# A change to a kernel

A Trainium2 kernel in raw Bass. Each change is traced through the code before it is run; then its result is given, and at the end why.

## The inputs

From the reference program:

~~~python
D_MODEL = 1024
BATCH = 1
SEQ = 256
DEPTH = 2
N_A_LAYERS = DEPTH // 2
N_B_LAYERS = DEPTH - N_A_LAYERS
POOL_WINDOWS = (2, 4, 8, 16)
N_POOL_GROUPS = len(POOL_WINDOWS)
POOL_GROUP = D_MODEL // N_POOL_GROUPS
N_HEADS = 16
QK_NOPE_DIM = 128
QK_ROPE_DIM = 64
QK_DIM = QK_NOPE_DIM + QK_ROPE_DIM
V_DIM = 128
Q_LORA_RANK = 256
KV_LORA_RANK = 128
ROPE_THETA = 10000.0
Q_BLOCK = 128
D_FF = 2816
RMS_EPS = 1e-6
N_EVEN = (DEPTH + 1) // 2
N_ODD = DEPTH // 2
N_NORMS = 6
D_FF_2 = ((8 * D_MODEL // 3 + 127) // 128) * 128
FFN_RES = 0.5
SB_HEADS = 8
SB_HEAD_DIM = 64
SB_WIDTH = SB_HEADS * SB_HEAD_DIM
SB_BLOCK = 128
CONV_CH = D_MODEL // 2
CONV_WIDTH = 31
EVEN_IN = 3 * SB_WIDTH + 2 * CONV_CH
EVEN_OUT = SB_WIDTH + CONV_CH
GLA_HEADS = 4
GLA_KEY = D_MODEL // 2
GLA_VAL = D_MODEL
GLA_DK = GLA_KEY // GLA_HEADS
GLA_DV = GLA_VAL // GLA_HEADS
GATE_RANK = 16
GATE_TAU = 16.0
GLA_CHUNK = 64
ODD_IN = 2 * GLA_KEY + 2 * GLA_VAL + GATE_RANK
NORM_EPS = 1e-6
def setup_inputs(seed=0):
    out = dict(first_inputs(seed))
    for name, value in second_inputs(seed + 1).items():
        if name != "x":
            out[name + "_2"] = value
    return out
def setup_inputs(seed=0):
    import zlib
    import numpy as np
    out = dict(_drawn_inputs(seed))
    spreads = {}
    factors = {'ffn_pre_norm': 2.786,
     'ffn_post_norm': 3.488,
     'kv_in_norm': 7.073,
     'ckv_norm': 7.119,
     'q_lora_norm': 8.0,
     'conv_ln_b_2': 3.471,
     'gla_b_gate_2': 8.0}
    for name, (base, spread) in spreads.items():
        noise = np.random.default_rng([zlib.crc32(name.encode()), seed]).standard_normal(out[name].shape)
        drawn = base * np.exp(spread * noise) if base else spread * noise
        out[name] = __import__('jax').numpy.asarray(drawn.astype(out[name].dtype))
    for name, factor in factors.items():
        out[name] = (out[name] * factor).astype(out[name].dtype)
    return out
~~~

## The kernel

This version passes the check below. Parts that the changes do not touch are left out, as marked.

~~~python
import concourse.bass as bass
from concourse import mybir
from contextlib import ExitStack
P = 128
TOKENS, D, F = 256, 1024, 2816
TT = TOKENS // P
KD = D // P
NF = F // P
HEADS, ROPE, NOPE = 16, 64, 128
GROUP = 4
SB_PAIRS = 4
CONV_W, CONV_TILES = 31, 4
# ... lines 13 to 15 left out
ROWS_LEFT = NF - 2 * PAIRS
# ... lines 17 to 20 left out
STAGES = (("ffn", 0), ("pool", 0), ("ffn", 1), ("kv", 0), ("ffn", 2), ("mla", 0), ("ffn", 3), ("final", 0),
          ("ffn", 4), ("hyb", 0), ("ffn", 5), ("ffn", 6), ("gla", 0), ("ffn", 7))
A_TILES = {"ffn": NF, "pool": 1, "kv": 2, "mla": 13, "final": 0, "hyb": 14, "gla": 16}
B_TILES = {"ffn": NF, "mla": 4, "gla": 1}
PRE_GAINS = ("ffn0", "pool", "ffn1", "kv", "ffn2", "mla", "ffn3", "ffn4", "hyb", "ffn5", "ffn6", "gla", "ffn7")
COL = {name: KD * i for i, name in enumerate(PRE_GAINS)}
# ... lines 27 to 33 left out
ROW_USERS = ("pool", "final", "ffn4", "hyb", "ffn5", "ffn6", "gla", "ffn7")
def stage_plan(stages):
    plan, at = [], dict(a=0, b=0, update=0, norm=0, square=0, xt=0, ffn=0, row=0, y=0, scaled=0, deferred=0, turned=0,
                        halves=0)
    for kind, i in stages:
        name = kind + str(i) if kind == "ffn" else kind
        second = kind in ("hyb", "gla") or (kind == "ffn" and i >= 4)
        reuse = bool(plan) and plan[-1]["kind"] == "kv"
        late = kind == "ffn" and not reuse
        raw = late or kind in ("mla", "gla")
        mixers = [p["kind"] for p in plan if p["kind"] != "final"]
        ahead = bool(mixers) and mixers[-1] == "ffn"
        before = plan[-1] if plan else None
        crossed = bool(before) and before["second"] and raw
        early = raw and bool(before) and not crossed and before["kind"] in ("ffn", "mla")
        opened = late and bool(plan)
# ... lines 50 to 55 left out
        if kind == "mla":
            s["norm"] = plan[0]["norm"]
        s["norm_mid"] = at["norm"] + rooted
        s["gates"] = NF * at["deferred"] + at["ffn"] - at["deferred"]
# ... lines 60 to 62 left out
        plan.append(s)
        at["a"] += A_TILES[kind]
# ... lines 65 to 67 left out
        at["xt"] += kind != "final" and not reuse
        at["turned"] += kind != "final" and not reuse
# ... lines 70 to 72 left out
        at["y"] += kind not in ("kv", "final")
        at["scaled"] += 0 if kind == "final" or reuse or raw else 3 if kind in SCALED else 2
        at["deferred"] += late
        at["halves"] += halved or kind == "gla"
    return plan, at
def build(nc, wa, wb, x, cols_in, rows_in, ident_in, trig_in, pool_in, penal_in, sb_in, gla_in, gate_in, taps_in,
# ... lines 79 to 81 left out
    plan, total = stage_plan(stages)
    NA, NB, NORMS = total["a"], total["b"], total["norm"] + 2
    kinds = [s["kind"] for s in plan]
    ctx = ExitStack()
    with ctx:
# ... lines 87 to 232 left out
        a_hi, a_lo, a_free = sem("a_hi"), sem("a_lo"), sem("a_free")
# ... lines 234 to 284 left out
        def pair_bank(p):
            return Y[:, p, :]
        def p_bank(i):
            return (Y if i < HEADS - 2 else X)[:, i % 2, :]
        def o_bank(i):
            return (Y if i < HEADS - 2 else X)[:, 2 + i % 2, 0:TOKENS]
        def head_gain(k):
            at = COL["gla_ng"] + k % 2
            return cols[:, at:at + 1]
        def z_bank(i):
            return X[:, i % 4, :]
        def weight_places(s):
            if s["b"] % 2:
                return dict(b21=0, b22=1, b11=2, b12=3), 0
            return dict(b12=0, b11=1, b21=2, b22=3), 512
        def raw_halves(s):
            return tuple(v.rearrange("p a b -> p (a b)")[:, 16:1552] for v in ((xh, xl) if s["reuse"] else (oh2, ol2)))
        def weight_block(s, name):
            at = 512 * weight_places(s)[0][name]
            return rawB_pair[:, at:at + 512]
        def raw_block(s, name):
            places, skip = weight_places(s)
            at = 512 * places[name] - skip
            return tuple(v[:, at:at + 512] for v in raw_halves(s))
        def sum_block(s, name):
            order = ("u3", "u1", "u2", "u4") if s["b"] % 2 else ("u1", "u3", "u2", "u4")
            at = 512 * order.index(name)
            return sum_hi[:, at:at + 512], sum_lo[:, at:at + 512]
        def prod_block(name):
            at = P * ("a11", "a12", "r4", "a22", "r3", "s1", "s2").index(name)
            return prod_hh[:, at:at + P], prod_hl[:, at:at + P]
        def left_tile(s, m):
            if m in (0, 3):
                return tuple(v[:, 0:D] for v in raw_halves(s))
            p = (s["b"] + m) % 2
            return hiB[p], loB[p]
        def pair_bank_of(s, f):
            if f == 1:
                return X[:, 2, :]
            return X[:, 3, :]
        def tap(c, j):
            w = COL["conv_w"] + CONV_W * c + j
            return s_pad[:, c, j:j + TOKENS], cols[:, w:w + 1]
        block = ctx.enter_context(nc.Block())
        def oh(i):
            return xh[:, i, :] if i < 8 else oh2[:, i - 8, :]
        def ol(i):
            return xl[:, i, :] if i < 8 else ol2[:, i - 8, :]
        def loads(n, p):
            return 8 * (n - p) + 16
        def bank_view(tile, *dims):
            names = "abcd"[:len(dims)]
            spec = "p (" + " ".join(names) + ") -> p " + " ".join(names)
            return tile[:, :].rearrange(spec, **dict(zip(names, dims)))
        def wait_y(engine, s, t, half=1):
            engine.wait_ge(y_part, 4 * s["y"] + 2 * t + half + 1)
        def wait_h(engine, s, t, half=1):
            if s["update"] == 0:
                engine.wait_ge(x_loaded[t], 16)
            else:
                place = 2 * half + t if s["crossed"] else 2 * t + half
                engine.wait_ge(h_done, 4 * (s["update"] - 1) + place + 1)
        def wait_h_all(engine, s):
            engine.wait_ge(h_done, 4 * s["update"])
        HALF = [slice(0, 512), slice(512, 1024)]
        HEAD_AFTER = (0, 3, 5, 7)
        @block.sync
        def _(sp):
            def load_A(n, p, first=False):
                if not first:
                    sp.wait_ge(a_lo, n - 1)
                sp.dma_start(rawA[p][:, :], wa[n]).then_inc(a_loaded[p], 16)
            def load_B(n, p, first=False):
                if not first:
                    sp.wait_ge(b_lo, n - 1)
                sp.dma_start(rawB[p], wb[n]).then_inc(b_loaded[p], 16)
            sp.dma_start(ident[:, :], ident_in).then_inc(ident_loaded, 16)
            sp.dma_start(cols[:, 0:KD], cols_in[:, 0:KD]).then_inc(gain_loaded, 16)
            for t in range(TT):
                sp.dma_start(h[:, t, :], x[t]).then_inc(x_loaded[t], 16)
# ... lines 365 to 375 stand in the diff
                    if not a:
                        sp.dma_start(cols[:, KD:NCOL], cols_in[:, KD:NCOL]).then_inc(const_loaded, 16)
                    load_B(b + 1, (b + 1) % 2, first=not a)
                    load_A(a + 2, a % 2)
                    def pair_loads(j):
                        load_A(a + 1 + 2 * j, (a + 1) % 2)
                        load_A(a + 2 + 2 * j, a % 2)
                        sp.wait_ge(w_sum_done, pairs + j)
                        sp.wait_ge(b_lo, b + 2 * j)
                        for p in range(2):
                            sp.dma_start(rawB[(b + p) % 2], wb[b + p + 2 * j]).then_inc(b_loaded[(b + p) % 2], 16)
                    for j in range(1, PAIRS + 1):
# ... lines 388 to 396 stand in the diff
                    for n in range(a + 5, a + 13):
# ... lines 398 to 409 stand in the diff
                sp.wait_ge(h_done, 4 * (total["update"] - 1) + 3 + half)
                sp.dma_start(out[1][:, HALF[half]], h[:, 1, HALF[half]]).then_inc(out_done, 16)
            sp.wait_ge(out_done, 48)
        @block.gpsimd
        def _(pool):
            nc.gpsimd.memset(minus_half[:, :], -0.5).then_inc(half_set, 1)
            nc.gpsimd.memset(flag[:, 0:1], 0.0).then_inc(a_free, 2)
            nc.gpsimd.memset(flag[:, 1:2], 0.0).then_inc(b_free, 2)
            pool.wait_ge(half_set, 1)
            def load_row(r):
                user = [s for s in plan if s["name"] == ROW_USERS[r]]
                if not user:
                    return
                if r >= 2:
                    before = [s for s in plan if s["name"] == ROW_USERS[r - 2]][0]
                    pool.wait_ge(h_done, 4 * before["update"] + 4)
                pool.dma_start(row_gain[r % 2][:, :], rows_in[r:r + 1, :].partition_broadcast(P)
                               ).then_inc(row_loaded[r % 2], 16)
            pending, eps_taken, sums_taken = [], [0], [0]
            for s in plan:
                def power(n):
                    nc.gpsimd.tensor_tensor(rstd[:, n:n + 1], ms_eps[:, n:n + 1], minus_half[:, :],
                                            ALU.pow).then_inc(rstd_done, 1)
                def powers(lo, hi):
                    for n in range(lo, hi):
                        eps_taken[0] += 1
                        pool.wait_ge(eps_done, eps_taken[0])
                        power(n)
                def sum_power(n, square, eps=EPS):
                    sums_taken[0] += 1
                    pool.wait_ge(ms_done, square)
                    nc.gpsimd.tensor_scalar(ms_eps[:, n:n + 1], ms[:, n, 0:1], ms[:, n, 1:2], eps, ALU.add, ALU.add
                                            ).then_inc(sum_eps, 1)
                    pool.wait_ge(sum_eps, sums_taken[0])
                    power(n)
                before_mixer = {"ffn1": ("mla",), "final": ("hyb",), "ffn5": ("gla",)}.get(s["name"], ())
                if s["late"]:
                    n = s["norm"]
                    powers(n, n + 2)
                    if s["second"]:
                        nc.gpsimd.tensor_scalar(half_root[:, :], ms_eps[:, n:n + 2], EPS, None, ALU.mult
                                                ).then_inc(token_factor, 1)
                    else:
                        pool.wait_ge(rstd_done, n + 2)
                        nc.gpsimd.tensor_scalar(half_root[:, :], rstd[:, n:n + 2], 0.5, None, ALU.mult
                                                ).then_inc(token_factor, 1)
                elif not s["reuse"] and s["kind"] != "mla":
                    sum_power(s["norm"], s["square"] + 2)
                    if s["kind"] == "pool" or s["raw"]:
                        sum_power(s["norm"] + 1, s["square"] + 4)
                    else:
                        powers(s["norm"] + 1, s["norm"] + 2)
                if s["a"] == 0:
                    load_row(0)
                    pool.wait_ge(a_hi, 4)
                    if "pool" in kinds:
                        pool.dma_start(pool_c, pool_in).then_inc(phase_loaded["pool"], 16)
                    load_row(1)
                while pending:
                    load_row(pending.pop())
                for k in before_mixer:
                    if k not in kinds:
                        continue
                    pool.wait_ge(h_done, 4 * s["update"])
                    if k == "mla":
                        pool.dma_start(trig, trig_in).then_inc(phase_loaded[k], 16)
                        pool.dma_start(mask_r[:, :], penal_in).then_inc(phase_loaded[k], 16)
                        nc.gpsimd.tensor_copy(ident_r[:, :], ident[:, :]).then_inc(m_set, 1)
                        nc.gpsimd.memset(k_rope.rearrange("p a b -> p (a b)"), 0.0).then_inc(m_set, 1)
                    if k == "hyb":
                        pool.dma_start(s_const, sb_in).then_inc(phase_loaded[k], 16)
                        pool.dma_start(s_taps, taps_in).then_inc(taps_loaded, 16)
                        nc.gpsimd.memset(s_q.rearrange("p a b c -> p (a b c)"), 0.0).then_inc(s_zeroed, 1)
                        pool.wait_ge(phase_loaded[k], 16)
                        nc.gpsimd.tensor_copy(mask_r[:, :], s_pen).then_inc(s_zeroed, 1)
                    if k == "gla":
                        pool.wait_ge(a_hi, s["a"] + 8)
                        pool.dma_start(arena[:, 0:20 * P], gla_in).then_inc(phase_loaded[k], 16)
                        pool.dma_start(g_gate, gate_in).then_inc(phase_loaded[k], 16)
                        nc.gpsimd.memset(g_lr[0:32, :], 1.0).then_inc(g_ones, 1)
# ... lines 490 to 494 left out
                elif s["kind"] == "hyb":
# ... lines 496 to 499 left out
                elif s["kind"] == "gla":
# ... lines 501 to 531 left out
        def _(act):
# ... lines 533 to 537 left out
            def split_A(n, p, part=None):
                if isinstance(n, int) and n >= NA:
                    return
                if part != 1 or isinstance(n, int) and n == 0:
                    act.wait_ge(a_loaded[p], loads(n, p))
                    act.wait_ge(a_free, n + 1)
                    if isinstance(n, int) and plan[1]["kind"] == "pool" and n == plan[1]["a"]:
                        act.wait_ge(pool_weighted, 1)
                cut = slice(0, 2 * D) if part is None else slice(D * part, D * part + D)
                ins = nc.scalar.activation(hiA[p][:, cut], rawA[p][:, cut], ACT.Copy)
                if part != 0:
                    ins.then_inc(a_hi, 1)
                return ins
# ... lines 551 to 603 left out
            def ffn(s):
                a, b, e = s["a"], s["b"], NF * s["ffn"]
                taken = (NF - 1) * s["ffn"]
# ... lines 607 to 616 left out
                elif s["reuse"]:
                    split_A(a + 1, (a + 1) % 2, 0).then_inc(lead_hi, 1)
                    split_A(a + 1, (a + 1) % 2, 1)
                elif a and not s["ahead"]:
# ... lines 621 to 630 left out
                elif s["late"]:
# ... lines 632 to 646 left out
                    act.wait_ge(p_sum_done, pairs + j + 1)
                    act.wait_ge(b_free, b + 2 * j + 2)
                    nc.scalar.activation(prod_hh[:, 0:3 * P], prod[:, 0:3 * P], ACT.Copy).then_inc(p_sum_hi, 1)
                    act.wait_ge(all_sums_psum, pairs + j)
                    nc.scalar.activation(prod_hh[:, 3 * P:7 * P], prod[:, 3 * P:7 * P], ACT.Copy).then_inc(p_sum_hi, 1)
                def left_weights(m):
                    n = b + 2 * PAIRS + m
                    act.wait_ge(b_loaded[n % 2], loads(n, n % 2))
                    if m in (0, 3):
                        act.wait_ge(b_free, (n if m == 0 else n - 2) + 2)
                    else:
                        act.wait_ge(all_sums_psum, pairs + PAIRS)
                    nc.scalar.activation(left_tile(s, m)[0], rawB[n % 2], ACT.Copy).then_inc(b_hi, 1)
                def left_product(m):
                    f, p = 2 * PAIRS + m, m % 2
                    act.wait_ge(prod_done, e + 1 + f)
                    nc.scalar.activation(prod_hh[:, TOKENS * m:TOKENS * m + TOKENS],
                                         prod[:, 512 * p:512 * p + TOKENS], ACT.Copy).then_inc(prod_hi, 1)
                def joint_copy(bank, at):
                    nc.scalar.activation(sums[:, at:at + 512], bank, ACT.Copy).then_inc(joint_copied, 1)
                raw_parts(0)
                def evict(f, p):
                    bank = X[:, 2, :] if isinstance(f, int) and f == 1 else X[:, 3, :]
                    act.wait_ge(up_psum, e + 1 + f)
                    if not isinstance(f, int) or f > 1:
                        act.wait_ge(prod_done, e + f - 1)
                    nc.scalar.activation(act_sh[:, :, p, :], bank.rearrange("p (a b) -> p a b", b=TOKENS), ACT.Copy
                                         ).then_inc(evicted, 1)
                def silu(f, p):
                    if s["late"]:
                        act.wait_ge(gate_scaled, s["gates"] + 1 + f)
                    elif not isinstance(f, int) or f:
                        act.wait_ge(evicted, taken + f)
                    if s["late"] or not isinstance(f, int) or f:
                        nc.scalar.activation(act_s[:, p, :], act_s[:, p, :], ACT.Silu).then_inc(silu_done, 1)
                    else:
                        act.wait_ge(gate_psum, s["ffn"] + 1)
                        nc.scalar.activation(act_s[:, p, :], X[:, 0, 0:TOKENS], ACT.Silu).then_inc(silu_done, 1)
                if a:
                    split_A(a + 2, a % 2, 0)
                if s["late"]:
                    act.wait_ge(root_psum, s["deferred"] + 1)
                    nc.scalar.activation(root, Y[:, 0, 0:TOKENS], ACT.Copy).then_inc(root_done, 1)
                if s["reuse"]:
                    latent_root()
                split_A(a + 2, a % 2, 1 if a else 0)
                silu(0, 0)
                if a == 0:
                    split_A(a + 2, a % 2, 1)
                if s["reuse"]:
                    latent_hi()
                evict(1, 1)
                silu(1, 1)
                split_A(a + 3, (a + 1) % 2)
                with act.Fori(1, PAIRS) as j:
                    product_parts(j - 1)
                    sum_parts(j - 1)
                    evict(2 * j, 0)
                    split_A(a + 2 * j + 2, a % 2)
                    silu(2 * j, 0)
                    raw_parts(j)
                    evict(2 * j + 1, 1)
                    silu(2 * j + 1, 1)
                    split_A(a + 2 * j + 3, (a + 1) % 2)
                f = 2 * PAIRS
                product_parts(PAIRS - 1)
                sum_parts(PAIRS - 1)
                evict(f, 0)
                split_A(a + f + 2, a % 2)
                silu(f, 0)
                left_weights(0)
                left_product(0)
                act.wait_ge(w_sum_lo, pairs + PAIRS)
                joint_copy(X[:, 0, :], 0)
                evict(f + 1, 1)
                silu(f + 1, 1)
                split_A(a + f + 3, (a + 1) % 2)
                act.wait_ge(all_sums_psum, pairs + PAIRS)
                joint_copy(Y[:, 3, :], 1536)
                left_product(1)
# ... lines 727 to 739 stand in the diff
                if s["second"]:
                    norm_out(s)
            def pooling(s):
                norm_in(s)
                xt_hi(s, "pool")
            def latent(s):
                norm_in(s)
                xt_hi(s, "kv", range(6))
                second_hi(s, "ffn2", range(4))
                xt_hi(s, "kv", (6, 7))
                split_A(s["a"] + 2, (s["a"] + 2) % 2, 0).then_inc(lead_hi, 1)
                split_A(s["a"] + 2, (s["a"] + 2) % 2, 1)
                second_hi(s, "ffn2", range(4, KD))
            def latent_square():
                act.wait_ge(kv_psum, 1)
                nc.scalar.activation(kv_sq, Y[:, 2, 0:TOKENS], ACT.Square, scale=P ** -0.5).then_inc(kv_squared, 1)
            def latent_root():
                act.wait_ge(kv_root, 1)
                nc.scalar.activation(kv_r, Y[:, 1, 0:TOKENS], ACT.Copy).then_inc(kv_root_out, 1)
            def latent_hi():
                act.wait_ge(ckv_normed, 1)
                nc.scalar.activation(ckvh[:, :], kv_n, ACT.Copy).then_inc(ckv_hi, 1)
            def mla(s):
                a, b = s["a"], s["b"]
                raw_squares(s, 0)
                warm(ACT.Exp)
                xt_hi(s, "mla")
                split_B(b, b % 2)
                raw_squares(s, 1)
                def values(g):
                    for t in range(TT):
                        act.wait_ge(mproj_psum, 8 * g + 1 + t)
                        nc.scalar.activation(m_v[:, g % 2, t, :], X[:, t, :], ACT.Copy
                                             ).then_inc(mproj_free[t], 1)
                for t in range(TT):
                    act.wait_ge(cq_psum, t + 1)
                    mean_square(s["norm_mid"] + t, Y[:, 2 + t, 0:2 * P], m_p[:, t, 0:2 * P], (2 * P) ** -0.5)
                values(0)
                split_B(b + 1, (b + 1) % 2)
                for k in range(2):
                    act.wait_ge(cq_t, k + 1)
                    nc.scalar.activation(cqh[:, k, :], X[:, 2 + k, 0:TOKENS], ACT.Copy,
                                         scale=cols[:, COL["q_lora"] + k:COL["q_lora"] + k + 1]).then_inc(cq_hi, 1)
                def projections(g, head=None):
                    n = a + 2 + g
                    if g:
                        values(g)
                    for i in range(GROUP):
                        if g and i < 2:
                            exps(head, (i,))
                        if g == 1 and i >= 2:
                            split_A(n, n % 2, i - 2)
                        act.wait_ge(mproj_psum, 8 * g + i + 3)
                        nc.scalar.activation(m_qk[:, g % 2, i, :], X[:, i % 2 if g else i, :], ACT.Copy
                                             ).then_inc(mproj_free[i % 2], 1)
                    if g == 1:
                        split_B(b + g + 1, (b + g + 1) % 2)
                def exps(i, tiles=range(TT)):
                    if tiles[0] == 0:
                        act.wait_ge(mmax_done, i + 1)
                        if i >= 2:
                            act.wait_ge(mp_t, i - 1)
                    for t in tiles:
                        c0, c1 = (0, P) if t == 0 else (P, 384)
                        nc.scalar.activation(m_p[:, i % 2, c0:c1], X[:, 2 + i % 2, c0:c1], ACT.Exp,
                                             bias=m_nmax[:, i, t:t + 1], scale=QK_SCALE,
                                             accum_out=m_sum[:, i, t:t + 1]).then_inc(mexp_done, 1)
                def copy_pt(i):
                    act.wait_ge(mp_t, i + 1)
                    if i >= 2:
                        act.wait_ge(mo_psum, i - 1)
                    nc.scalar.activation(m_pt[:, i % 2, :], p_bank(i)[:, 0:384], ACT.Copy).then_inc(mpt_done, 1)
                def out_hi(i):
                    act.wait_ge(mo_psum, i + 1)
                    nc.scalar.activation(oh(i), o_bank(i), ACT.Copy).then_inc(mo_hi, 1)
                split_A(a + 2, a % 2)
                projections(0)
                for i in range(HEADS):
                    if i >= 2:
                        out_hi(i - 2)
                    if i < 12 and i % 4 == 1:
                        projections(i // 4 + 1, i)
                        copy_pt(i - 1)
                        continue
# ... lines 824 to 1046 left out
            for s in plan:
                if s["kind"] == "final":
# ... lines 1049 to 1052 left out
        def _(dve):
# ... lines 1054 to 1068 left out
            def split_A(n, p):
                if isinstance(n, int) and n >= NA:
                    return
                dve.wait_ge(a_hi, n + 1)
                nc.vector.tensor_tensor(loA[p][:, :], rawA[p][:, :], hiA[p][:, :].bitcast(f32),
                                        ALU.subtract).then_inc(a_lo, 1)
# ... lines 1075 to 1089 left out
            def norm_in(s, dst=None, src=None):
                for t in range(TT):
# ... lines 1092 to 1095 left out
                    if t and s["kind"] in SCALED:
# ... lines 1097 to 1099 left out
                        continue
# ... lines 1101 to 1119 left out
            def weigh_pooling(n):
                gain = row_gain[0].rearrange("p (g r c) -> p g r c", g=4, r=1).broadcast_to([P, 4, 2, 256])
                raw = rawA[n % 2].rearrange("p (g r c) -> p g r c", g=4, r=2)
                dve.wait_ge(row_loaded[0], 16)
                dve.wait_ge(a_loaded[n % 2], loads(n, n % 2))
                nc.vector.tensor_tensor(raw, raw, gain, ALU.mult).then_inc(pool_weighted, 1)
# ... lines 1126 to 1137 left out
            def update(s, factor):
# ... lines 1139 to 1145 left out
                crossed = s is not plan[-1] and plan[plan.index(s) + 1]["crossed"]
# ... lines 1147 to 1168 left out
            def ffn(s):
                a, b, e = s["a"], s["b"], NF * s["ffn"]
                taken = (NF - 1) * s["ffn"]
                if s["reuse"]:
# ... lines 1173 to 1175 left out
                    latent_eps(plan[plan.index(s) - 1])
# ... lines 1177 to 1189 left out
                elif a == 0:
# ... lines 1191 to 1196 left out
                elif not s["reuse"]:
# ... lines 1198 to 1244 left out
                def product_sums(j):
                    dve.wait_ge(prod_done, NF * s["ffn"] + 2 * j + 2)
# ... lines 1247 to 1267 left out
                    n = b + 2 * PAIRS + m
                    high, low = left_tile(s, m)
                    dve.wait_ge(b_hi, n + 1)
                    nc.vector.tensor_tensor(low, rawB[n % 2], high.bitcast(f32), ALU.subtract).then_inc(b_lo, 1)
                def left_product_low(m):
                    p = m % 2
                    dve.wait_ge(prod_hi, ROWS_LEFT * s["ffn"] + m + 1)
                    cut = slice(TOKENS * m, TOKENS * m + TOKENS)
                    nc.vector.tensor_tensor(prod_hl[:, cut], prod[:, 512 * p:512 * p + TOKENS],
                                            prod_hh[:, cut].bitcast(f32), ALU.subtract).then_inc(prod_lo, 1)
                if s["late"]:
                    gate, up = X[:, 0, 0:TOKENS], X[:, 1, 0:TOKENS]
                    if s["opened"]:
                        gate, up = Y[:, 2, 0:TOKENS], Y[:, 3, 0:TOKENS]
                    dve.wait_ge(root_done, s["deferred"] + 1)
                    dve.wait_ge(gate_psum, s["ffn"] + 1)
                    nc.vector.tensor_tensor(act_s[:, 0, :], gate, root, ALU.mult).then_inc(gate_scaled, 1)
                else:
                    dve.wait_ge(up_psum, e + 1)
                    nc.vector.tensor_copy(act_h[:, 0, :], X[:, 1, 0:TOKENS]).then_inc(gate_scaled, 1)
                if s["reuse"]:
                    latent_norm()
                if s["late"]:
                    dve.wait_ge(up_psum, e + 1)
                    product(0, 0, up)
                else:
                    dve.wait_ge(gate_scaled, s["gates"] + 1)
                    product(0, 0)
                if s["reuse"]:
                    latent_lo()
                split_A(a + 2, a % 2)
                outer_sums(0)
                rooted(1, 1)
                third_sum(0)
                product(1, 1)
                product_sums(0)
                fourth_sum(0)
                raw_low(0)
                with dve.Fori(1, PAIRS) as j:
                    product_low(j - 1)
                    split_A(a + 2 * j + 1, (a + 1) % 2)
                    sum_low(j - 1)
                    rooted(2 * j, 0)
                    outer_sums(j)
                    product(2 * j, 0)
                    split_A(a + 2 * j + 2, a % 2)
                    raw_low(j)
                    rooted(2 * j + 1, 1)
                    third_sum(j)
                    product(2 * j + 1, 1)
                    product_sums(j)
                    fourth_sum(j)
                f = 2 * PAIRS
                joints = 5 * s["ffn"]
                product_low(PAIRS - 1)
                split_A(a + f + 1, (a + 1) % 2)
                sum_low(PAIRS - 1)
                rooted(f, 0)
                product(f, 0)
                split_A(a + f + 2, a % 2)
                left_weights_low(0)
                left_product_low(0)
                dve.wait_ge(joint_copied, 2 * s["ffn"] + 1)
                nc.vector.tensor_tensor(Y[:, 0, :], Y[:, 0, :], sums[:, 0:512], ALU.add).then_inc(bank_joined, 1)
                rooted(f + 1, 1)
                product(f + 1, 1)
                split_A(a + f + 3, (a + 1) % 2)
                dve.wait_ge(all_sums_psum, pairs + PAIRS)
                nc.vector.tensor_tensor(sums[:, 512:1024], X[:, 1, :], sums[:, 0:512], ALU.add).then_inc(joint_chain, 1)
                dve.wait_ge(joint_chain, 3 * s["ffn"] + 1)
                nc.vector.tensor_tensor(Y[:, 1, :], Y[:, 1, :], sums[:, 512:1024], ALU.subtract).then_inc(joint_chain, 1)
                nc.vector.tensor_tensor(sums[:, 1024:1536], sums[:, 512:1024], X[:, 2, :], ALU.subtract
                                        ).then_inc(joint_chain, 1)
                dve.wait_ge(joint_copied, 2 * s["ffn"] + 2)
                dve.wait_ge(joint_chain, 3 * s["ffn"] + 2)
                nc.vector.tensor_tensor(Y[:, 1, :], Y[:, 1, :], sums[:, 1536:2048], ALU.add).then_inc(bank_joined, 1)
                dve.wait_ge(joint_chain, 3 * s["ffn"] + 3)
                nc.vector.tensor_tensor(Y[:, 2, :], Y[:, 2, :], sums[:, 1024:1536], ALU.add).then_inc(bank_joined, 1)
                nc.vector.tensor_tensor(Y[:, 3, :], Y[:, 3, :], sums[:, 1024:1536], ALU.subtract).then_inc(bank_joined, 1)
                left_product_low(1)
# ... lines 1348 to 1362 stand in the diff
                norm_in(s, pool_s, pool_m)
                n = s["a"] + 1
                dve.wait_ge(a_hi, n + 1)
                half_A(n, 0)
                xt_lo(s, "pool")
                half_A(n, 1, a_lo)
                update(s, 1.0)
            def final(s):
                gain = wait_row(s)
                for t in range(TT):
                    n = s["norm"] + t
                    if t:
                        add_eps(n, s["square"] + 2 * t + 2)
                    dve.wait_ge(rstd_done, n + 1)
                    for half in range(2):
                        cut = HALF[half]
                        nc.vector.scalar_tensor_tensor(h[:, t, cut], h[:, t, cut], rstd[:, n:n + 1], gain[:, cut],
                                                       ALU.mult, ALU.mult).then_inc(h_done, 1)
            def rotate(out_ap, straight, swapped, tmp, done):
                chain[0] += 2
                nc.vector.tensor_tensor(tmp[:, 0, :], straight, trig[:, 0, :], ALU.mult).then_inc(vec_chain, 1)
                nc.vector.tensor_tensor(tmp[:, 1, :], swapped, trig[:, 1, :], ALU.mult).then_inc(vec_chain, 1)
                dve.wait_ge(vec_chain, chain[0])
                nc.vector.tensor_tensor(out_ap, tmp[:, 0, :], tmp[:, 1, :], ALU.add).then_inc(done, 1)
            def latent(s):
                norm_in(s)
                xt_lo(s, "kv", range(4))
                split_A(s["a"] + 1, (s["a"] + 1) % 2)
                xt_lo(s, "kv", range(4, KD))
                second_lo("ffn2", range(4))
                dve.wait_ge(lead_hi, 1)
                half_A(s["a"] + 2, 0, lead_lo)
                second_lo("ffn2", range(4, KD))
                dve.wait_ge(a_hi, s["a"] + 3)
                half_A(s["a"] + 2, 1, a_lo)
            def latent_turned():
                dve.wait_ge(phase_loaded["mla"], 32)
                dve.wait_ge(kv_psum, 2)
                chain[0] += 2
                nc.vector.tensor_tensor(kv_rot[:, 0, :], Y[:, 3, 0:TOKENS], trig[:, 0, :], ALU.mult).then_inc(vec_chain, 1)
                nc.vector.tensor_tensor(kv_rot[:, 1, :], Y[:, 3, TOKENS:512], trig[:, 1, :], ALU.mult).then_inc(vec_chain, 1)
            def latent_keys():
                dve.wait_ge(vec_chain, chain[0])
                dve.wait_ge(m_set, 2)
                for r in range(2):
                    rows = slice(64 * r, 64 * r + 64)
                    nc.vector.tensor_tensor(k_rope[rows, r, :], kv_rot[rows, 0, :], kv_rot[rows, 1, :], ALU.add
                                            ).then_inc(k_rope_done, 1)
            def latent_eps(s):
                n = s["norm_mid"]
                dve.wait_ge(kv_var, 1)
                nc.vector.tensor_scalar(ms_eps[:, n:n + TT], Y[:, 0, 0:2 * TT:2], EPS, None, ALU.add).then_inc(kv_eps, 1)
            def latent_norm():
                dve.wait_ge(kv_root_out, 1)
                nc.vector.scalar_tensor_tensor(kv_n, Y[:, 2, 0:TOKENS], cols[:, COL["ckv"]:COL["ckv"] + 1], kv_r,
                                               ALU.mult, ALU.mult).then_inc(ckv_normed, 1)
            def latent_lo():
                dve.wait_ge(ckv_normed, 1)
                dve.wait_ge(ckv_hi, 1)
                nc.vector.tensor_tensor(ckvl[:, :], kv_n, ckvh[:, :].bitcast(f32), ALU.subtract).then_inc(ckv_lo, 1)
            def mla(s):
                a, b = s["a"], s["b"]
                xt_lo(s, "mla")
                split_B(b, b % 2)
                for t in range(TT):
                    token = s["norm"] + t
                    dve.wait_ge(ms_done, s["square"] + 2 * t + 2)
                    link(nc.vector.tensor_scalar(ms_eps[:, token:token + 1], ms[:, token, 0:1], ms[:, token, 1:2], EPS,
                                                 ALU.add, ALU.add))
                for t in range(TT):
                    n, token = s["norm_mid"] + t, s["norm"] + t
                    dve.wait_ge(ms_done, s["square_mid"] + t + 1)
                    nc.vector.scalar_tensor_tensor(ms_eps[:, n:n + 1], ms_eps[:, token:token + 1], EPS, ms[:, n, 0:1],
                                                   ALU.mult, ALU.add).then_inc(eps_done, 1)
                for t in range(TT):
                    n = s["norm_mid"] + t
                    dve.wait_ge(rstd_done, n + 1)
                    nc.vector.tensor_scalar(cq_s[:, t, :], Y[:, 2 + t, 0:2 * P], rstd[:, n:n + 1], None, ALU.mult
                                            ).then_inc(cqs_done, 1)
                dve.wait_ge(a_hi, a + 2)
# ... lines 1443 to 1454 left out
                def projections(g):
                    if g == 1:
                        split_A(a + 3, (a + 3) % 2)
                    elif g:
# ... lines 1459 to 1508 left out
            def hyb(s):
# ... lines 1510 to 1514 left out
                def conv(n, tiles):
                    for m in range(n):
# ... lines 1517 to 1525 left out
                        elif taken[c] == 0:
# ... lines 1527 to 1719 left out
            for s in plan:
                {"ffn": ffn, "pool": pooling, "kv": latent, "mla": mla, "final": final, "hyb": hyb,
                 "gla": gla}[s["kind"]](s)
        @block.tensor
        def _(pe):
# ... lines 1725 to 1745 left out
            def transposes(s, t, parts=(0, 1), fill=(0, 0)):
# ... lines 1747 to 1751 left out
                for part in parts:
# ... lines 1753 to 1757 left out
                    for k in (range(0, 3), range(3, KD))[part]:
# ... lines 1759 to 1761 left out
                        elif copied:
# ... lines 1763 to 1769 left out
            def first_transposes(s):
                before = plan[plan.index(s) - 1]["kind"]
# ... lines 1772 to 1780 left out
                if before == "final":
                    transposes(s, 0, (0, 1), (14, 2))
                elif before == "mla":
                    transposes(s, 0, (1,))
                elif not s["early"]:
# ... lines 1786 to 1789 left out
                transposes(s, 1, (0,), (8, 0) if before == "final" else (0, 0))
            def following(s):
                n = plan.index(s) + 1
                if n < len(plan) and plan[n]["early"]:
                    transposes(plan[n], 0, (0,) if s["kind"] == "mla" else (0, 1))
# ... lines 1795 to 1829 left out
            def first_block(s, out_ap, other_ap, done, other_done, between=None):
                n = s["a"]
                for j, dst in enumerate((out_ap, other_ap)):
                    if s["reuse"] and j == 0:
                        pe.wait_ge(lead_lo, 1)
                    elif n:
# ... lines 1836 to 1876 left out
            def ffn(s):
                a, b, e = s["a"], s["b"], NF * s["ffn"]
# ... lines 1879 to 1884 left out
                def latent_roots():
                    n = plan[plan.index(s) - 1]["norm_mid"]
# ... lines 1887 to 1936 left out
                def gate_up(f, p, fresh=False):
                    if fresh and a == 0:
                        pe.wait_ge(head_lo, 4)
                    elif fresh:
# ... lines 1941 to 1943 left out
                    if not fresh:
                        pe.wait_ge(evicted, (NF - 1) * s["ffn"] + f - 1)
# ... lines 1946 to 2022 left out
                pe.wait_ge(b_lo, b + NF - 1)
# ... lines 2024 to 2027 left out
                pe.wait_ge(b_lo, b + NF)
# ... lines 2029 to 2520 left out
            for s in plan:
                if s["kind"] != "final":
                    {"ffn": ffn, "pool": pooling, "kv": latent, "mla": mla, "hyb": hyb, "gla": gla}[s["kind"]](s)
def shape_constants():
# ... lines 2525 to 2533 left out
    for g, w in enumerate((2, 4, 8, 16)):
# ... lines 2535 to 2540 left out
    before = (i[:, None] < i[None, :]).astype(np.float32)
# ... lines 2542 to 2558 left out
def lay_out(w):
# ... lines 2560 to 2573 left out
    for kind, i in STAGES:
        if kind == "ffn":
            g, u, d = ffns[i]
            wa.append(np.stack([column_tiles(g), column_tiles(u)], 2))
            rows = d.reshape(NF, P, 2, 512)
            if not sum(len(t) for t in wb) % 2:
                rows = np.concatenate([rows[n:n + 1, :, ::-1] if n < 2 * PAIRS and n % 2 == 0 else rows[n:n + 1]
                                       for n in range(NF)])
            wb.append(rows.reshape(NF, P, D))
# ... lines 2583 to 2637 left out
    for n, (c, j) in enumerate((c, j) for c in range(CONV_TILES) for j in range(PE_TAPS[c])):
# ... lines 2639 to 2654 left out
~~~

## The check

Each version is built for the chip and then run in the instruction-level simulator with its race detector on. The run must end, and the outputs must be finite and agree with the reference within bounds. A version can fail by a data race, a semaphore race, a deadlock, NaN or inf, wrong values, a read of memory that it has not written, or a refusal by the build. The simulator fills memory that was never written with NaN and refuses most reads of bytes that still belong to an earlier tile. The race detector takes semaphore waits and drains, with what follows from them, as order. Queue order serves between TensorE's matmuls and transposes, except in the row-tile case below; on another engine it does not order a compute instruction's write after an earlier compute instruction's read, whatever the distance. It also counts as data races, when nothing orders them, two engines on one PSUM bank and 32-partition quadrant, reads included; two matmuls from different row tiles of one tiling mode into one bank and quadrant; and two Pool instructions in which different Q7 cores both read or both write the same 16 partitions, the cores being counted from each operand's start partition. A wait on an engine's compute instruction covers its earlier compute instructions. Most reads of SBUF or PSUM bytes last written under another tensor's name are refused, padding included.

## Change 1, to the kernel above

~~~diff
--- before.py
+++ after.py
@@ -365,11 +365,14 @@
             sp.dma_start(rawA[0][:, 0:512], wa[0][:, 0:512]).then_inc(head_loaded[0], 16)
             sp.dma_start(rawA[0][:, 512:D], wa[0][:, 512:D]).then_inc(head_loaded[1], 16)
             sp.dma_start(rawA[0][:, D:2 * D], wa[0][:, D:2 * D]).then_inc(a_loaded[0], 16)
+            fetched = False
             for s in plan:
+                if s["kind"] == "final":
+                    continue
                 a, b = s["a"], s["b"]
                 if s["kind"] == "ffn":
                     pairs = PAIRS * s["ffn"]
-                    if a:
+                    if a and not fetched:
                         load_A(a, a % 2)
                     load_A(a + 1, (a + 1) % 2, first=not a)
                     load_B(b, b % 2, first=not a)
@@ -388,9 +391,12 @@
                         pair_loads(j)
                     load_A(a + NF - 1, (a + NF - 1) % 2)
                     load_B(b + NF - 2, b % 2)
+                    if a + NF < NA:
+                        load_A(a + NF, a % 2)
                     load_B(b + NF - 1, (b + 1) % 2)
                 elif s["kind"] == "mla":
-                    load_A(a, a % 2)
+                    if not fetched:
+                        load_A(a, a % 2)
                     for g in range(4):
                         load_A(a + 1 + g, (a + 1 + g) % 2)
                         load_B(b + g, (b + g) % 2)
@@ -398,12 +404,14 @@
                         load_A(n, n % 2)
                 elif s["kind"] == "gla":
                     for n in range(a, a + 16):
-                        load_A(n, n % 2)
+                        if n > a or not fetched:
+                            load_A(n, n % 2)
                         if n == a:
                             load_B(b, b % 2)
                 else:
-                    for n in range(a, a + A_TILES[s["kind"]]):
+                    for n in range(a + fetched, a + A_TILES[s["kind"]]):
                         load_A(n, n % 2)
+                fetched = s["kind"] == "ffn"
             sp.wait_ge(h_done, 4 * (total["update"] - 1) + 2)
             sp.dma_start(out[0], h[:, 0, :]).then_inc(out_done, 16)
             for half in range(2):
@@ -727,13 +735,16 @@
                 left_weights(1)
                 left_weights(2)
                 evict(f + 2, 0)
+                if a:
+                    split_A(a + f + 4, a % 2)
                 silu(f + 2, 0)
                 left_product(2)
                 left_weights(3)
-                split_A(a + f + 4, a % 2)
                 evict(f + 3, 1)
                 silu(f + 3, 1)
                 left_product(3)
+                if not a:
+                    split_A(a + f + 4, a % 2)
                 split_A(a + f + 5, (a + 1) % 2)
                 if a == 0:
                     act.wait_ge(const_loaded, 16)
@@ -1348,15 +1359,18 @@
                 left_weights_low(1)
                 rooted(f + 2, 0)
                 product(f + 2, 0)
-                if a == 0 and plan[1]["kind"] == "pool":
-                    weigh_pooling(plan[1]["a"])
                 left_weights_low(2)
                 left_product_low(2)
+                if a:
+                    split_A(a + f + 4, a % 2)
+                elif plan[1]["kind"] == "pool":
+                    weigh_pooling(plan[1]["a"])
                 left_weights_low(3)
-                split_A(a + f + 4, a % 2)
                 rooted(f + 3, 1)
                 product(f + 3, 1)
                 left_product_low(3)
+                if not a:
+                    split_A(a + f + 4, a % 2)
                 update(s, 0.5)
             def pooling(s):
                 dve.wait_ge(phase_loaded["pool"], 16)
~~~

### Trace

1. The hunks in order.
   - SP: a flag `fetched` is added and `final` is skipped. An ffn loads tile `a` only when `a and not fetched`.
   - SP, ffn tail: `load_A(a + NF, a % 2)` moves into the ffn, between `load_B(b + NF - 2, ...)` and `load_B(b + NF - 1, ...)`. It touches `rawA` and `a_loaded`.
   - SP, mla, gla and else branches: each drops its first load when `fetched`.
   - ACT: for `a` nonzero, `split_A(a + f + 4, a % 2)` moves between `evict(f + 2, 0)` and `silu(f + 2, 0)`. For `a == 0` it moves after `left_product(3)`. It touches `hiA`, `a_hi`, `a_free`.
   - DVE: `split_A(a + f + 4)` moves before `left_weights_low(3)` for `a` nonzero, and after `left_product_low(3)` for `a == 0`. `weigh_pooling` moves after `left_product_low(2)`. It touches `rawA`, `loA`, `a_lo`, `pool_weighted`.

2. Constants. NF = 2816/128 = 22. The left rows are m = 0..3, so `ROWS_LEFT` = 4, `PAIRS` = 9 and f = 18. The moved split is tile a+22, the first A tile of the next stage, of the same parity as `a`. The argument `a % 2` fits both the load and the split.

3. Is every A tile loaded exactly once?
   - ffn0 has a=0 and loads 22 at its tail. pool then runs `range(22 + 1, 23)`, which is empty, and `fetched` becomes False.
   - ffn1 has a=23: it loads 23 itself, then 45 at its tail. kv runs `range(46, 47)` and loads 46.
   - ffn2 has a=47, `fetched` False: it loads 47, and 69 at the tail. mla skips 69 and loads 70 onward, 13 tiles.
   - ffn3 (a=82) loads 82, and 104 at the tail. `final` continues and leaves `fetched` True, so ffn4 (a=104) skips its first load; it fetches 126 for hyb, which runs `range(127, 140)`.
   - ffn5 (a=140) loads 140 and fetches 162 for ffn6. ffn6 fetches 184 for gla, which skips n=184 yet still issues `load_B(b, b % 2)`.
   - ffn7 (a=200): 222 equals NA, so `if a + NF < NA` blocks the fetch.
   Each tile is loaded once and in rising order, so `loads(n, p)` still counts right; for tile 22 it is 8·22+16 = 192, twelve loads.

4. Can the earlier load overwrite `rawA` that is still read? `load_A(a+22)` waits `a_lo >= a+21`, which is the DVE split of tile a+20, `split_A(a + f + 2, a % 2)`. That split waited `a_hi`, so ACT's read of the raw tile is covered too. Both readers are finished, and the load is ordered by the semaphore itself, not by the queue.

5. Can the new SP order block? The tail is load_A(a+21), load_B(b+20) on `b_lo >= b+19`, load_A(a+22) on `a_lo >= a+21`, then load_B(b+21) on `b_lo >= b+20`. DVE runs `split_A(a + f + 2)` before `left_weights_low(0)`, so when b_lo is at b+19, a_lo is already at a+21. The new load adds no wait that is not already met. b+21 then waits for `left_weights_low(1)`, which on DVE precedes every moved line.

6. ACT, `a` nonzero. Might the split before `silu(f + 2, 0)` wait for something that needs that silu?
   - It waits `a_loaded` for a+22, which step 5 shows needs only m=0 work.
   - It waits `a_free >= a+23`, tile a+20 consumed by PE. The line that increments `a_free` is left out, but `evict(f+2)` has just waited `up_psum` e+21, which is gate_up(20) finished.
   - The printed loop has the same arrangement: `evict(2 * j, 0)`, `split_A(a + 2 * j + 2, a % 2)`, `silu(2 * j, 0)`, also tile f+2 after evict f. With f=20 the count is identical.
   No cycle forms here.

7. Is `hiA[a % 2]` free at that point? DVE's earlier read of it, the split of a+20, lies before the load through `a_lo`, and ACT waits for that load. PE's reads are covered by the `a_free` wait. `loA` follows: DVE waits `a_hi >= a+23`, which carries ACT's `a_free` wait. Both writes stay ordered however early they move.

8. DVE, `a` nonzero. The split waits for ACT's split, which sits before `silu(f+2)`; DVE's `product(f + 2, 0)` already needed that silu. So a_hi has been raised by then. `left_weights_low(3)` follows and waits `b_hi` b+22; ACT reaches `left_weights(3)` after `left_product(2)`, which needs `prod_done` from product(20), already issued. This closes.

9. Did the old split's place supply order that product(21) needs? The old a_hi wait covered ACT through `left_weights(3)`. The wait of `left_weights_low(3)` on b_hi b+22 still covers that, ahead of `product(f + 3, 1)`. On the PE side the old wait reached gate_up(20); `silu(f + 3, 1)` comes after `evict(f + 3, 1)`, which waited up_psum e+22. The bodies of `rooted` and `product` are left out, but their own waits do not change. The remaining coverage lost, for `a == 0`, is on ACT's split of tile 22 and on `pool_weighted`, which product does not touch.

10. The `a == 0` path. DVE order is now left_product_low(2), weigh_pooling, left_weights_low(3), product(21), left_product_low(3), split_A(22). `weigh_pooling` waits `row_loaded[0]`, issued by Pool in its first stage, and `a_loaded[0] >= 192`, issued by SP without needing any later DVE work. ACT's `split_A(22)` waits `pool_weighted >= 1`, raised earlier on DVE than anything ACT then waits on. DVE's split waits a_hi 23, which ACT raises right after `left_product(3)`; DVE's `left_product_low(3)` needs that same ACT step. ACT's copy therefore reads the weighted bytes, and DVE's subtraction reads the same.

11. Is the order of a_hi and a_lo increments kept? ACT: tile 21 at `split_A(a + f + 3)`, then 22, then `a + f + 5`. DVE: 21, then 22, then the next stage's. Each count still names one tile, and a single engine raises each semaphore in tile order. ACT and DVE queues are strict FIFO by the Trainium skill's TensorE page, and the cross-engine order relied on above comes from semaphore waits.

12. Weighing. No buffer, bank or operand is new; only times move. The riskiest access is the earlier ACT write of `hiA[a % 2]` for tile a+22, closed by `act.wait_ge(a_free, n + 1)` with `sp.wait_ge(a_lo, n - 1)` behind the load. The deadlock candidates close in steps 5, 6, 8 and 10. The forecast is that the version passes; the residual doubt lies in the omitted PE lines.

Verdict before the run: it passes the check (chance of passing: 88 in 100).

### Result

The version passed the check. It also gave the right result on a Trainium2 chip.

## Why change 1 passed

A near version failed with a data race:

~~~text
RaceCondition: Single-core race (core 0)
WRITE(rawA0) without proper synchronization with prior op READ(rawA0) which is Activation instruction #653, but this WRITE is only synchronized with Activation instructions through #650. The current op is SDMA packets on HWDGE queue of SP (qSPDynamicHW) engines 0,1,2,3,4,5,6,7,8,9,10,11,12,13,14,15 (#204 on engine 0).
Prior Instruction I-2099 : ACT Activation wait:S[a_free]>=105 out=[dt.float32r@hiA0_set:[[2048, 128], [1, 2048]]] in=[dt.float32@rawA0_set:[[2048, 128], [1, 2048]], 0, 1, 0] func=ActivationFunctionType.Copy  update:S[a_hi]++1
[cut]
~~~

From that version to this one:

~~~diff
--- before.py
+++ after.py
@@ -366,7 +366,9 @@
             sp.dma_start(rawA[0][:, 512:D], wa[0][:, 512:D]).then_inc(head_loaded[1], 16)
             sp.dma_start(rawA[0][:, D:2 * D], wa[0][:, D:2 * D]).then_inc(a_loaded[0], 16)
-            for i, s in enumerate(plan):
+            fetched = False
+            for s in plan:
+                if s["kind"] == "final":
+                    continue
                 a, b = s["a"], s["b"]
-                fetched = bool(i) and s["kind"] != "final" and plan[i - 1]["kind"] == "ffn"
                 if s["kind"] == "ffn":
                     pairs = PAIRS * s["ffn"]
@@ -410,4 +412,5 @@
                     for n in range(a + fetched, a + A_TILES[s["kind"]]):
                         load_A(n, n % 2)
+                fetched = s["kind"] == "ffn"
             sp.wait_ge(h_done, 4 * (total["update"] - 1) + 2)
             sp.dma_start(out[0], h[:, 0, :]).then_inc(out_done, 16)
~~~

The early fetch could most easily have broken where `final` stands between two ffn stages. ffn3 has `a` = 82, and its tail runs `load_A(a + NF, a % 2)` for tile 104. `final` has no A tiles, so ffn4 also has `a` = 104. With `if s["kind"] == "final": continue`, `final` never reaches `fetched = s["kind"] == "ffn"`. The flag stays True, and `if a and not fetched:` skips ffn4's own load.

The near version tested `plan[i - 1]["kind"] == "ffn"`. For ffn4 the previous entry is `final`, so tile 104 was loaded twice. The second `load_A` again waits only for `a_lo` 103, the end of tile 102's split, already met. Nothing orders it after ACT's copy of tile 104.

The message fits: the prior reader waits `a_free` >= 105, which is n + 1 for n = 104. It reads all 2048 columns of `rawA0`, and the writer is SP's DMA.

The deciding rule comes from the code: the wait in `load_A` protects a slot only when each tile is loaded once. On a chip the second DMA would write the same bytes but add 16 to `a_loaded[0]`, so later waits could pass early (not run).

The trace in hindsight. The forecast was right. Step 3 decided it: it followed `fetched` across `final` and found tile 104 loaded once, which is exactly where the near version loads twice. Steps 4 to 8 and 10 rightly close the overwrite and deadlock risks of the moved loads and splits.

False in step 3: "loads 70 onward, 13 tiles". mla owns 13 tiles, 69 to 81, but with `fetched` set it loads 70 to 81, which is twelve. The conclusion stands.

Step 12 named the `hiA` write as riskiest; the near run shows that the repeated load of `rawA` was the closer danger.

Step 6's `a_free` increment and step 9's `rooted` and `product` bodies are left out of the print. The pass settles those doubts, and the doubt about PE lines, for this version.

To carry over. When a load is prefetched by the preceding stage, run the "already fetched" flag through stages that own no tiles and count the loads of each tile. A slot wait indexed by tile number is already met for a repeated load and does not protect the first copy's reader.
